# A change to a kernel

A Trainium2 kernel in raw Bass. Each change is traced through the code before it is run; then its result is given, and at the end why.

## The inputs

From the reference program:

~~~python
D_MODEL = 1024
BATCH = 1
SEQ = 256
DEPTH = 2
N_EVEN = (DEPTH + 1) // 2
N_ODD = DEPTH // 2
HEAD_DIM = 64
CONV_W = 3
A_W = D_MODEL // 2
B_W = D_MODEL - A_W
POOL_WINDOWS = (2, 4, 8, 16)
N_POOL = len(POOL_WINDOWS)
POOL_G = B_W // N_POOL
EV_IN_W = 3 * A_W + B_W
MIX_W = A_W + B_W
H_FOX = D_MODEL // (2 * HEAD_DIM)
H_MOBA = D_MODEL // (2 * HEAD_DIM)
H_ATT = H_FOX + H_MOBA
ATT_W = H_ATT * HEAD_DIM
OD_IN_W = 3 * ATT_W + H_FOX
ATTN_SCALE = HEAD_DIM ** -0.5
FOX_Q_BLOCK = 128
MOBA_BLOCK = 256
MOBA_TOPK = 3
MOBA_Q_CHUNK = 32
T5_BUCKETS = 32
T5_MAX_DIST = 128
FORGET_BIAS_INIT = 2.0
D_FF = 2816
RMS_EPS = 1e-6
GRID_W = 64
CTX_LEN = 256
N_MIXERS = 2
N_A = (DEPTH + 1) // 2
N_B = DEPTH // 2
MLA_HEADS = 8
QK_NOPE = 128
QK_ROPE = 64
V_DIM = 128
QK_DIM = QK_NOPE + QK_ROPE
Q_LORA = 384
KV_LORA = 256
ROPE_THETA = 10000.0
Q_BLOCK = 128
GM_CHUNK = 128
GM_GROUPS = 8
GM_HALF = 2 * D_MODEL
GM_GROUP_DIM = GM_HALF // GM_GROUPS
FFN_HIDDEN = 4 * D_MODEL
N_MOD = 6
def setup_inputs(seed=0):
    out = dict(first_inputs(seed))
    for name, value in second_inputs(seed + 1).items():
        if name != "x":
            out[name + "_2"] = value
    return out
def setup_inputs(seed=0):
    import zlib
    import numpy as np
    out = dict(_drawn_inputs(seed))
    spreads = {}
    factors = {'ffn_conv_b': 7.127,
     'ctx_2': 3.587,
     'norm_mix_g_2': 3.264,
     'mla_q_a_norm_2': 8.0,
     'mla_kv_a_norm_2': 8.0,
     'mla_q_norm_2': 8.0,
     'mla_k_norm_2': 8.0,
     'gm_ln_g_2': 5.544,
     'gm_ln_b_2': 24.295,
     'gm_bs_2': 5.722,
     'norm_ffn_g_2': 4.521}
    for name, (base, spread) in spreads.items():
        noise = np.random.default_rng([zlib.crc32(name.encode()), seed]).standard_normal(out[name].shape)
        drawn = base * np.exp(spread * noise) if base else spread * noise
        out[name] = jnp.asarray(drawn.astype(out[name].dtype))
    for name, factor in factors.items():
        out[name] = (out[name] * factor).astype(out[name].dtype)
    return out
~~~

## The kernel

This version passes the check below. Parts that the changes do not touch are left out, as marked.

~~~python
from contextlib import ExitStack
import concourse.bass as bass
from concourse import mybir
F32 = mybir.dt.float32
F32R = mybir.dt.float32r
ALU = mybir.AluOpType
ACT = mybir.ActivationFunctionType
AX = mybir.AxisListType
P = 128
S = 256
TT = S // P
D = 1024
# ... lines 13 to 16 left out
GMH = 2048
EPS = 1e-6
SLOTS = 4
# ... lines 20 to 30 left out
C_ID, C_U, C_MASK, C_TAB, C_COS, C_SIN = 0, 128, 384, 512, 576, 704
# ... lines 32 to 44 left out
class Aff:
    def __init__(self, c, reg=None, k=0):
        self.c, self.reg, self.k = c, reg, k
    def __add__(self, n):
        return Aff(self.c + n, self.reg, self.k)
    def __sub__(self, n):
        return self + (-n)
    def __mul__(self, n):
        return Aff(self.c * n, self.reg, self.k * n)
def val(x):
    if not isinstance(x, Aff):
        return x
    return x.c if x.reg is None else x.reg * x.k + x.c
def build(nc, I, out):
    ctx = ExitStack()
    with ctx:
# ... lines 61 to 70 left out
        side = sb("side", [P, SLOTS, 1024])
        acc = sb("acc", [P, 5, 1024])
# ... lines 73 to 75 left out
        st = sb("st", [P, 88])
# ... lines 77 to 83 left out
        rstd = sb("rstd", [P, 40])
        half = sb("half", [P, 8])
        rel = sb("rel", [33, 8])
        ps = [ctx.enter_context(nc.psum_tensor(f"ps{i}", [P, 512], F32)) for i in range(8)]
        ident = cst[:, C_ID:C_ID + P]
# ... lines 89 to 117 left out
        def add(src, kb, n, at=0):
            width.append(sum(k * m for _, k, m, _ in (src if isinstance(src, list) else [(0, kb, n, 0)])))
            straight[len(width) - 1] = src if isinstance(src, list) else [(src, kb, n, at)]
# ... lines 121 to 182 left out
        T_WO = len(width)
        for j in range(4):
            add(t_src(I["mla_wo_2"][0], 2), 2, D, j)
        T_RELU0 = add_paired(*relu_sources(0), R_STEPS)
        T_GMV = len(width)
        gm_w = I["gm_w_in_2"][0]
        gmv_v = kview(gm_w)
        for j in range(8):
            add(lambda j: gmv_v[:, 4 * (j % 2):4 * (j % 2) + 4, GMH + 512 * (j // 2):GMH + 512 * (j // 2) + 512],
                4, 512, j)
        GM_STEPS = GMH // 256
# ... lines 194 to 199 stand in the diff
        U_FFN1 = U_FFN0 + 16
        U_BC1 = U_FFN1 + 32
        U_RELU0 = U_BC1 + 3
        U_BC2 = U_RELU0 + 32
        U_GM = U_BC2 + 5
        U_BC3 = U_GM + 16
        raw_full = [sem(f"raw_full{i}") for i in range(SLOTS)]
        hi_done, lo_done, w_used = sem("hi_done"), sem("lo_done"), sem("w_used")
        side_full = [sem(f"side_full{i}") for i in range(SLOTS)]
        side_used = sem("side_used")
# ... lines 210 to 215 left out
        xhi_done, xn_ready = sem("xhi_done"), sem("xn_ready")
        acc_zero, ada_done, ada_ps, mod_step, mod_ready = (
            sem("acc_zero"), sem("ada_done"), sem("ada_ps"), sem("mod_step"), sem("mod_ready"))
# ... lines 219 to 232 left out
        GM = group("gm", "v", "mu", "sq", "rstd", "norm", "gain", "vn", "ws_in", "ws_ps", "ws", "bs_in", "u", "vs", "m_ps",
                   "t", "prod", "ahi", "a_ready")
        block = ctx.enter_context(nc.Block())
        NORM = {n: k for k, n in enumerate(
            ["ev", "ffn0", "od", "ffn1", "ctx", "lat", "relu0", "gm", "relu1"])}
        H_READY = {"ffn0": 0, "od": 2, "ffn1": 4, "final": 6, "lat": 8, "relu0": 10, "gm": 12, "relu1": 14, "out": 16}
        RSTD = {n: k for k, n in enumerate(
            ["ev", "ffn0", "od", "ffn1", "ctx", "final", "lat", "relu0", "gm", "relu1"])}
        RCOL = dict({n: 2 * k for n, k in NORM.items()}, final=18)
        RESIDUAL = {n: k for k, n in enumerate(["ffn0", "od", "ffn1", "final", "relu0", "gm", "relu1", "out"])}
        MOD_COUNT = {"ctx": 1, "lat": 1, "relu0": 2, "gm": 3, "relu1": 4}
        @block.sync
        def _(sp):
# ... lines 246 to 254 left out
            def load_gated(layer, base):
# ... lines 256 to 259 left out
                with sp.Fori(0, LOOP1 - LOOP0) as i:
# ... lines 261 to 263 left out
                    for m, (src, k, n) in enumerate(views):
# ... lines 265 to 270 left out
            def load_paired(f, w, base, steps, loop0, loop1):
# ... lines 272 to 274 left out
                with sp.Fori(0, (loop1 - loop0) // 2) as i:
# ... lines 276 to 280 left out
                    for m, (src, k, n) in enumerate(views):
# ... lines 282 to 312 left out
            for t in range(T_GMV, T_GM):
                load(t)
            load_paired(f_src(gm_w), t_src(I["gm_w_out_2"][0], 2), T_GM, GM_STEPS, 2, 6)
# ... lines 316 to 326 left out
        def _(act):
            def split(t):
                t = t if isinstance(t, Aff) else Aff(t)
                if t.c >= N_TILES:
                    return
                s, w = t.c % SLOTS, width[t.c]
                act.wait_ge(raw_full[s], val(Aff(landed[t.c], t.reg, t.k * 16 // SLOTS)))
                if t.c >= SLOTS:
                    act.wait_ge(w_used, val(t - (SLOTS - 1)))
                nc.scalar.activation(w_hi[s][:, 0:w], raw[s][:, 0:w], ACT.Copy).then_inc(hi_done, 1)
            act.dma_start(cst[:, :], I["consts"][:, 0:C_ALL]).then_inc(in_cst, 16)
            def squares(name, src):
                for t in range(TT):
# ... lines 340 to 347 left out
                    nc.scalar.activation(junk, src[:, t, :], ACT.Square, accum_out=st[:, c:c + 1]).then_inc(sq_done, 1)
            def gains(name, gain, shift=None):
                k = NORM[name]
# ... lines 351 to 354 left out
                for i in range(4):
                    act.wait_ge(xt_ps, 4 * k + i + 1)
                    for m in range(2):
                        b = 2 * i + m
                        if shift is None:
# ... lines 360 to 416 left out
            def gated(n, base):
                g = FFN[n]
                def step(j, par):
# ... lines 420 to 430 left out
                    nc.scalar.activation(a_hi[:, par * 512:par * 512 + 512], f_p, ACT.Copy).then_inc(g["ahi"], 1)
# ... lines 432 to 461 left out
            def at_exp(i):
                act.wait_ge(AT["max"], 2 * i + 2)
                src = at_s[:, i % 2, :] if i < FOX else ps[i % 2]
                for t, (c0, c1) in enumerate(SEG):
                    nc.scalar.activation(at_s[:, i % 2, c0:c1], src[:, c0:c1], ACT.Exp,
                                         bias=st[:, 32 + 4 * (i % 2) + t:33 + 4 * (i % 2) + t],
                                         accum_out=st[:, 34 + 4 * (i % 2) + t:35 + 4 * (i % 2) + t]).then_inc(AT["exp"], 1)
# ... lines 469 to 502 left out
            for t in range(KT):
                nc.scalar.activation(wk(KVL * t, KVL), kva[:, t, 0:KVL], ACT.Square, accum_out=st[:, 48 + t:49 + t]).then_inc(LA["lsq"], 1)
            for t in range(TT):
                nc.scalar.activation(wk(KT * KVL + QL * t, QL), cq[:, t, :], ACT.Square, accum_out=st[:, 52 + t:53 + t]).then_inc(LA["lsq"], 1)
            for t in range(KT):
                nc.scalar.activation(wk(KT * KVL + TT * QL + ROPE * t, ROPE), kva[:, t, KVL:], ACT.Square, accum_out=st[:, 64 + t:65 + t])\
# ... lines 509 to 524 left out
            def la_values(i):
# ... lines 526 to 529 left out
                for t in range(KT):
                    nc.scalar.activation(la_junk[:, NOPE * t:NOPE * t + NOPE], ps[t // 2][:, 256 * (t % 2):256 * (t % 2) + NOPE], ACT.Square,
                                         accum_out=st[:, 72 + t:73 + t]).then_inc(LA["a_sq"], 1)
                for t in range(TT):
                    nc.scalar.activation(la_junk[:, KT * NOPE + QKD * t:KT * NOPE + QKD * t + QKD], ps[2][:, QKD * t:QKD * t + QKD], ACT.Square,
                                         accum_out=st[:, 76 + t:77 + t]).then_inc(LA["a_sq"], 1)
# ... lines 536 to 545 left out
            for i in range(MH + 1):
# ... lines 547 to 551 left out
                if i < MH:
                    act.wait_ge(LA["max"], i + 1)
                    for t in range(TT):
                        nc.scalar.activation(la_p[:, t, :], ps[4 + t][:, :], ACT.Exp, scale=QKD ** -0.5,
                                             bias=st[:, 82 + t:83 + t], accum_out=st[:, 84 + t:85 + t]).then_inc(LA["exp"], 1)
# ... lines 557 to 564 left out
            def relu(n, base):
                g = RELU[n]
                def step(j, par):
                    f = j * 2 + (base - 1) if j.c else Aff(base)
                    act.wait_ge(w_used, val(f + 1))
                    nc.scalar.activation(r_r, ps[par][:, :], ACT.Relu).then_inc(g["relu"], 1)
                    split(f + 4)
                    act.wait_ge(g["sq"], val(j + 1))
                    nc.scalar.activation(a_hi[:, par * 512:par * 512 + 512], r_s[par], ACT.Copy).then_inc(g["ahi"], 1)
                    if j.c:
                        split(f + 5)
                for j in range(2):
                    step(Aff(j), j % 2)
                with act.Fori(0, 6) as i:
                    for m in range(2):
                        step(Aff(2 + m, i, 2), m)
                for j in range(14, R_STEPS):
                    step(Aff(j), j % 2)
            norm("relu0", h, lambda b: mod[:, 40 + b:41 + b], lambda b: mod[:, 32 + b:33 + b], late=T_RELU0 + 3)
            relu(0, T_RELU0)
            norm("gm", h, lambda b: mod[:, 24 + b:25 + b], lambda b: mod[:, 16 + b:17 + b], late=T_GMV + 3)
            gm_v = wk(0, 4096).rearrange("p (t d) -> p t d", t=TT)
# ... lines 587 to 596 stand in the diff
                    junk = ps[4 + c][:, :] if t else acc[:, 3 + c // 2, 512 * (c % 2):512 * (c % 2) + 512]
# ... lines 598 to 603 stand in the diff
                f = j * 2 + (T_GM - 1) if j.c else Aff(T_GM)
                act.wait_ge(w_used, val(f + 1))
                nc.scalar.activation(gm_u, ps[par][:, :], ACT.Gelu).then_inc(GM["u"], 1)
                split(f + 4)
                act.wait_ge(GM["prod"], val(j + 1))
                nc.scalar.activation(a_hi[:, par * 512:par * 512 + 512], gm_t[par], ACT.Copy).then_inc(GM["ahi"], 1)
                if j.c:
                    split(f + 5)
            act.wait_ge(GM["ws"], 2)
            for j in range(2):
                gm_step(Aff(j), j % 2)
            with act.Fori(0, 2) as i:
                for m in range(2):
                    gm_step(Aff(2 + m, i, 2), m)
            for j in range(6, GM_STEPS):
                gm_step(Aff(j), j % 2)
# ... lines 620 to 654 left out
        gm_v = wk(0, 4096).rearrange("p (t d) -> p t d", t=TT)
        gm_bs, gm_wst, gm_ws = wk(4096, 1024), wk(5120, 1024), wk(6144, 1024)
# ... lines 657 to 661 left out
        def _(dve):
            steps = [0]
            def chain(ins):
                steps[0] += 1
                ins.then_inc(dve_step, 1)
                dve.wait_ge(dve_step, steps[0])
            def split(t):
                t = t if isinstance(t, Aff) else Aff(t)
                if t.c >= N_TILES:
                    return
                s, w = t.c % SLOTS, width[t.c]
                dve.wait_ge(hi_done, val(t + 1))
                nc.vector.tensor_tensor(w_lo[s][:, 0:w], raw[s][:, 0:w], w_hi[s][:, 0:w].bitcast(F32), ALU.subtract)\
                    .then_inc(lo_done, 1)
            def scale(name, src):
                for t in range(TT):
                    dve.wait_ge(rstd_ready, 2 * RSTD[name] + t + 1)
                    c = RCOL[name] + t
                    nc.vector.tensor_scalar(hs[:, t, :], src[:, t, :], rstd[:, c:c + 1], None, ALU.mult).then_inc(hs_ready, 1)
            def take(name):
                k = NORM[name]
                for i in range(4):
# ... lines 684 to 686 left out
                    nc.vector.tensor_tensor(xn_lo3[:, 2 * i:2 * i + 2, :], xf[:, 2 * i:2 * i + 2, :],
                                            xn_hi3[:, 2 * i:2 * i + 2, :].bitcast(F32), ALU.subtract).then_inc(xn_ready, 1)
# ... lines 689 to 693 left out
            def residual(name, last, gate=None):
                for t in range(TT):
# ... lines 696 to 699 left out
                    for c in range(2):
                        hv = h[:, t, 512 * c:512 * c + 512]
                        part = ps[4 + 2 * t + c][:, :]
                        if gate is not None:
                            tmp = wk(6144 + 512 * c, 512)
                            chain(nc.vector.tensor_tensor(tmp, part, gate[:, 512 * c:512 * c + 512], ALU.mult))
# ... lines 706 to 708 left out
            def ada(s, slot, kb, also=None):
                s = s if isinstance(s, Aff) else Aff(s)
                tile = side[:, s.c % SLOTS, :]
                dve.wait_ge(side_full[s.c % SLOTS], val(Aff(16 * (s.c // SLOTS + 1), s.reg, s.k * 4)))
                if also is not None:
                    nc.vector.scalar_tensor_tensor(acc[:, also, :], tile, cs[:, bass.ds(val(kb + 8), 1)], acc[:, also, :],
                                                   ALU.mult, ALU.add)
                nc.vector.scalar_tensor_tensor(acc[:, slot, :], tile, cs[:, bass.ds(val(kb), 1)], acc[:, slot, :],
                                               ALU.mult, ALU.add).then_inc(side_used, 1)
# ... lines 718 to 720 left out
            def shift_cols(dst, sums, layer, comp):
                return nc.vector.tensor_tensor(mod[:, dst:dst + 8], sums, bias_cols(layer, comp), ALU.add)
            def gain_cols(dst, sums, layer, comp, g):
                chain(shift_cols(dst, sums, layer, comp))
                return nc.vector.scalar_tensor_tensor(mod[:, dst:dst + 8], mod[:, dst:dst + 8], 1.0, g, ALU.add, ALU.mult)
            def gate_rows(slot, banks, unit):
                dve.wait_ge(side_full[unit % SLOTS], 16 * (unit // SLOTS + 1))
                for c in range(2):
                    last = nc.vector.tensor_tensor(acc[:, slot, 512 * c:512 * c + 512], ps[banks[c]][:, :],
                                                   side[:, unit % SLOTS, 512 * c:512 * c + 512], ALU.add)
                last.then_inc(side_used, 1)
# ... lines 732 to 746 left out
            chain(nc.vector.tensor_tensor(ev_s0[:, :, 1:272], ev_u[:, :, 1:272], ev_u[:, :, 0:271], ALU.add))
            chain(nc.vector.tensor_tensor(ev_s1[:, :, 3:272], ev_s0[:, 1:4, 3:272], ev_s0[:, 1:4, 1:270], ALU.add))
            chain(nc.vector.tensor_tensor(ev_s0[:, 2:4, 7:272], ev_s1[:, 1:3, 7:272], ev_s1[:, 1:3, 3:268], ALU.add))
            chain(nc.vector.tensor_tensor(ev_s1[:, 2, 15:272], ev_s0[:, 3, 15:272], ev_s0[:, 3, 7:264], ALU.add))
            sums = [ev_s0[:, 0, :], ev_s1[:, 0, :], ev_s0[:, 2, :], ev_s1[:, 2, :]]
            for g in range(4):
                nc.vector.tensor_tensor(ev_p[:, g, 0:16], sums[g][:, 16:32], pool_tab[:, g, :], ALU.mult)
                last = nc.vector.scalar_tensor_tensor(ev_p[:, g, 16:S], sums[g][:, 32:272], 1.0 / (2 << g),
                                                      ev_u[:, g, 32:272], ALU.mult, ALU.subtract)
            chain(last)
            nc.vector.tensor_tensor(ev_p[:, :, 0:16], ev_p[:, :, 0:16], ev_u[:, :, 16:32], ALU.subtract).then_inc(EV["pool_ready"], 1)
            for m in range(2):
# ... lines 759 to 761 left out
                nc.vector.tensor_tensor(ev_cv[:, :, 2:258], ps[(3 + 3 * m) % 4][:, :].rearrange("p (b t) -> p b t", b=2),
                                        ev_c, ALU.mult).then_inc(EV["prod"], 1)
                split(t + 4)
                dve.wait_ge(EV["tap2"], 2 * m + 2)
                for tap, done in ((1, EV["tap1"]), (0, EV["conv"])):
                    for b in range(2):
                        av = ev_a[:, b * S:b * S + S]
                        nc.vector.scalar_tensor_tensor(av, ev_cv[:, b, tap:tap + S], col("ev_conv_w", 4 * tap + 2 * m + b),
                                                       av, ALU.mult, ALU.add).then_inc(done, 1)
# ... lines 771 to 777 left out
                nc.vector.tensor_tensor(ev_y, ps[(4 + 3 * m) % 4][:, :], ev_a, ALU.mult).then_inc(EV["y"], 1)
# ... lines 779 to 791 left out
            def gated(n, base):
                g = FFN[n]
                def step(j, par, units):
                    u = j * 4 + (base - 2) if j.c else Aff(base)
                    dve.wait_ge(g["a0"], val(j * 2 + 2))
                    for shift, done in ((1, g["tap"]), (2, g["conv"])):
                        for b in range(2):
                            av = f_a0[:, b, shift:S]
                            tap = 2 - shift
                            nc.vector.scalar_tensor_tensor(av, ps[0][:, b * S:b * S + S - shift],
                                                           vcol("ffn_conv_w", j * 2 + (n * 3 * FFB + tap * FFB + b)),
                                                           av, ALU.mult, ALU.add).then_inc(done, 1)
# ... lines 804 to 808 left out
                    nc.vector.tensor_tensor(f_p, ps[1][:, :], f_s, ALU.mult).then_inc(g["prod"], 1)
# ... lines 810 to 813 left out
                    if units:
                        kb = j - LOOP0
# ... lines 816 to 851 left out
            def at_scores(i):
# ... lines 853 to 865 left out
                for t, (c0, c1) in enumerate(SEG):
                    c = 32 + 4 * (i % 2) + t
                    nc.vector.tensor_reduce(st[:, c:c + 1], s[:, c0:c1], AX.X, ALU.max, negate=True).then_inc(AT["max"], 1)
# ... lines 869 to 875 left out
            nc.vector.scalar_tensor_tensor(zf[:, 1, :], zf[:, 2, :], 2.0, zf[:, 0, :], ALU.mult, ALU.subtract).then_inc(AT["nabs"], 1)
# ... lines 877 to 879 left out
            nc.vector.tensor_scalar(zf[:, 4, :], ps[6][:, 0:16], -1.0, None, ALU.mult).then_inc(AT["f"], 1)
            for j in range(8):
                split(T_QK + j + 4)
            dve.wait_ge(ada_ps, 1)
            g_mix = vec[:, ROW["norm_mix_g_2"]:ROW["norm_mix_g_2"] + 8]
            shift_cols(0, ps[7][:, 16:24], 0, 0)
            gain_cols(8, ps[7][:, 24:32], 0, 1, g_mix)
            shift_cols(16, ps[7][:, 0:8], 0, 0)
# ... lines 888 to 897 left out
            for i in range(HEADS):
                dve.wait_ge(AT["exp"], 2 * i + 2)
                c = 34 + 4 * (i % 2)
                nc.vector.reciprocal(st[:, 40:42], st[:, c:c + 2]).then_inc(AT["rec"], 1)
                dve.wait_ge(AT["rec"], i + 1)
                for t, (c0, c1) in enumerate(SEG):
                    nc.vector.tensor_scalar(at_s[:, i % 2, c0:c1], at_s[:, i % 2, c0:c1], st[:, 40 + t:41 + t], None, ALU.mult)\
# ... lines 905 to 917 left out
            dve.wait_ge(side_full[U_BC1 % SLOTS], 16 * (U_BC1 // SLOTS + 1))
            for t in range(TT):
                dve.wait_ge(rstd_ready, 2 * RSTD["final"] + t + 1)
                final = nc.vector.scalar_tensor_tensor(h[:, t, :], h[:, t, :], rstd[:, 18 + t:19 + t],
                                                       side[:, U_BC1 % SLOTS, :], ALU.mult, ALU.mult)
# ... lines 923 to 927 left out
            for t in range(KT):
                nc.vector.tensor_scalar(kva[:, t, 0:KVL], kva[:, t, 0:KVL], rstd[:, 20 + t:21 + t], None, ALU.mult)\
                    .then_inc(LA["lscaled"], 1)
            for t in range(TT):
                nc.vector.tensor_scalar(cq[:, t, :], cq[:, t, :], rstd[:, 24 + t:25 + t], None, ALU.mult).then_inc(LA["lscaled"], 1)
            dve.wait_ge(ada_ps, 2)
            g_ffn = vec[:, ROW["norm_ffn_g_2"]:ROW["norm_ffn_g_2"] + 8]
            shift_cols(32, ps[4][:, 0:8], 0, 3).then_inc(side_used, 1)
# ... lines 936 to 939 left out
            chain(nc.vector.tensor_tensor(la_kpe, kva[:, :, KVL:], pe_g[:, 1:2, :].to_broadcast([P, KT, ROPE]), ALU.mult))
            def turn(x):
                v = [y.rearrange("p t (a s c) -> p t a s c", a=2, s=2) for y in (x, la_rot, sin)]
                for s in range(2):
                    last = nc.vector.tensor_tensor(v[1][:, :, :, s, :], v[0][:, :, :, 1 - s, :], v[2][:, :, :, s, :], ALU.mult)
                chain(last)
                chain(nc.vector.tensor_tensor(x, x, cos, ALU.mult))
                return nc.vector.tensor_tensor(x, x, la_rot, ALU.add)
            chain(turn(la_kpe[:, TT:KT, :]))
# ... lines 949 to 955 left out
            def la_normed(i):
                dve.wait_ge(LA["a_rstd"], i + 1)
                for m in range(2):
                    kv2 = ps[m][:, :].rearrange("p (t d) -> p t d", t=2)
                    r = rstd[:, 28 + 2 * m:30 + 2 * m].unsqueeze(2).to_broadcast([P, 2, NOPE])
                    nc.vector.tensor_tensor(la_kn[:, 2 * m:2 * m + 2, 0:NOPE], kv2[:, :, 0:NOPE], r, ALU.mult)
                nc.vector.tensor_tensor(la_kn[:, :, NOPE:], la_kpe, rstd[:, 28:32].unsqueeze(2).to_broadcast([P, KT, ROPE]),
                                        ALU.mult).then_inc(LA["kn"], 1)
                for t in range(TT):
                    last = nc.vector.tensor_scalar(la_qn[:, t, :], ps[2][:, QKD * t:QKD * t + QKD], rstd[:, 32 + t:33 + t],
                                                   None, ALU.mult)
                chain(last)
                qpe = la_qn[:, :, NOPE:]
                chain(nc.vector.tensor_tensor(qpe, qpe, pe_g[:, 0:1, :].to_broadcast([P, TT, ROPE]), ALU.mult))
# ... lines 970 to 972 left out
            for i in range(MH + 1):
# ... lines 974 to 976 left out
                if i < MH:
                    dve.wait_ge(LA["s_ps"], i + 1)
                    for t in range(TT):
                        last = nc.vector.tensor_reduce(st[:, 80 + t:81 + t], ps[4 + t][:, :], AX.X, ALU.max, negate=True)
                    chain(last)
                    nc.vector.tensor_scalar(st[:, 82:84], st[:, 80:82], QKD ** -0.5, None, ALU.mult).then_inc(LA["max"], 1)
# ... lines 983 to 988 left out
                if i < MH:
                    dve.wait_ge(LA["exp"], 2 * i + 2)
                    nc.vector.reciprocal(st[:, 86:88], st[:, 84:86]).then_inc(LA["rec"], 1)
                    dve.wait_ge(LA["rec"], i + 1)
                    for t in range(TT):
                        nc.vector.tensor_scalar(la_p[:, t, :], la_p[:, t, :], st[:, 86 + t:87 + t], None, ALU.mult)\
# ... lines 995 to 1000 left out
            def relu(n, base):
                g = RELU[n]
                def step(j, par, units):
                    f = j * 2 + (base - 1) if j.c else Aff(base)
                    dve.wait_ge(g["relu"], val(j + 1))
                    nc.vector.tensor_tensor(r_s[par], r_r, r_r, ALU.mult).then_inc(g["sq"], 1)
                    split(f + 4)
                    dve.wait_ge(g["ahi"], val(j + 1))
                    c = slice(par * 512, par * 512 + 512)
                    nc.vector.tensor_tensor(a_lo[:, c], r_s[par], a_hi[:, c].bitcast(F32), ALU.subtract).then_inc(g["a_ready"], 1)
                    if units:
                        kb = j - 2
                        for c in range(4):
                            ada(kb * 4 + (U_RELU0 + c), c, kb)
# ... lines 1015 to 1020 left out
                else:
                    dve.wait_ge(ada_ps, 6)
                    gate_rows(1, (2, 3), U_BC3)
                with dve.Fori(0, 4) as i:
                    for m in range(2):
                        step(Aff(2 + m, i, 2), m, n == 0)
                with dve.Fori(0, 2) as i:
                    for m in range(2):
                        step(Aff(10 + m, i, 2), m, False)
                for j in range(14, R_STEPS):
                    step(Aff(j), j % 2, False)
            norm("relu0", h, late=T_RELU0 + 3)
            relu(0, T_RELU0)
            residual("gm", T_GMV - 1, acc[:, 4, :])
            dve.wait_ge(ada_ps, 3)
# ... lines 1036 to 1050 stand in the diff
            nc.vector.tensor_scalar(st[:, 58:60], st[:, 56:58], -1.0 / GMH, None, ALU.mult).then_inc(GM["mu"], 1)
            dve.wait_ge(GM["mu"], 1)
            dve.wait_ge(GM["sq"], 8)
# ... lines 1054 to 1075 stand in the diff
                                        gm_bs[:, bass.ds(val(j * P), P)].unsqueeze(1).to_broadcast([P, 4, P]), ALU.add)\
                    .then_inc(GM["t"], 1)
                if more:
                    gm_slice(j + 1)
                split(f + 4)
                dve.wait_ge(GM["t"], val(j + 1))
                dve.wait_ge(GM["u"], val(j + 1))
                nc.vector.tensor_tensor(gm_t[par], gm_t[par], gm_u, ALU.mult).then_inc(GM["prod"], 1)
# ... lines 1084 to 1104 stand in the diff
            norm("relu1", h, late=T_RELU1 + 3)
            relu(1, T_RELU1)
            residual("out", N_TILES - 1, acc[:, 1, :])
        @block.tensor
        def _(pe):
            def parts(s, c, n):
                return w_hi[s][:, c:c + n], w_lo[s][:, c:c + n]
            def f_tile(t, bank, fresh=None):
                t = t if isinstance(t, Aff) else Aff(t)
                pe.wait_ge(lo_done, val(t + 1))
                for b in range(2):
                    o = ps[bank][:, b * S:b * S + S]
                    for k in range(KB):
                        if fresh is not None and b == 0 and k % 2 == 0:
                            pe.wait_ge(xn_ready, 4 * NORM[fresh] + k // 2 + 1)
# ... lines 1120 to 1124 left out
            def t_tile(t, blocks, first, last, x=(a_hi3, a_lo3), free=True, bank0=4, n=D, done=None, ends=False, fresh=None):
                t = t if isinstance(t, Aff) else Aff(t)
                pe.wait_ge(lo_done, val(t + 1))
                cuts = [(c, min(512, n - c)) for c in range(0, n, 512)]
                order = [(m, tt) for m in range(len(blocks)) for tt in range(TT)]
                if ends:
                    order.sort(key=lambda step: step[1])
                for at, (m, tt) in enumerate(order):
                    k = blocks[m]
                    if fresh is not None and tt == 0 and k % 2 == 0:
                        pe.wait_ge(xn_ready, 4 * NORM[fresh] + k // 2 + 1)
                    xh, xl = (y[:, k, tt * P:tt * P + P] for y in x)
                    begin, end = first and m == 0, last and m == len(blocks) - 1
                    for x_part, w_part in ((xh, 0), (xh, 1), (xl, 0)):
                        for c, (c0, cn) in enumerate(cuts):
                            w = parts(t.c % SLOTS, m * n + c0, cn)[w_part]
                            o = ps[bank0 + len(cuts) * tt + c][:, 0:cn]
                            ins = nc.tensor.matmul(o, x_part, w, start=begin and x_part is xh and w_part == 0,
                                                   stop=end and x_part is xl)
                    if ends and at == len(blocks) - 1:
                        ins.then_inc(tok0_done, 1)
                if free:
                    ins.then_inc(w_used, 1)
                elif done is not None:
                    ins.then_inc(done, 1)
            def norm(name):
                k = NORM[name]
                for t in range(TT):
                    pe.wait_ge(hs_ready, 2 * k + t + 1)
                    for b in range(KB):
                        c = (b % 2) * S + t * P
                        last = nc.tensor.transpose(ps[b // 2][:, c:c + P], hs[:, t, b * P:b * P + P], ident)
                        if t == TT - 1 and b % 2 == 1:
                            last.then_inc(xt_ps, 1)
            def columns(slot, bank, c0):
                for b in range(8):
                    last = nc.tensor.matmul(ps[bank][:, c0 + b:c0 + b + 1], acc[:, slot, b * P:b * P + P], ones[:, 0:1],
                                            start=True, stop=True)
                return last
# ... lines 1164 to 1171 left out
            for r in range(ROW_TILES):
                n = min(P, N_ROWS - r * P)
                last = nc.tensor.transpose(ps[4][:, r * P:r * P + n], stage[0:n, r, :], ident[0:n, 0:n])
            last.then_inc(vec_ps, 1)
            free = {4: (EV["pool"], 1), 5: (EV["pool"], 2), 6: (EV["gate"], 1), 7: (EV["prod"], 1)}
            for m in range(8):
                if m in free:
                    pe.wait_ge(*free[m])
                f_tile(T_EV + m, m % 4, fresh="ev" if m == 0 else None)
# ... lines 1181 to 1191 left out
            for j in range(4):
                if j < 3:
                    pe.wait_ge(EV["a_ready"], j + 1)
                t_tile(T_EVO + j, (2 * j, 2 * j + 1), j == 0, j == 3, ends=j == 3)
# ... lines 1196 to 1200 left out
            def gated(n, base):
                g = FFN[n]
                def f_step(j):
# ... lines 1204 to 1206 left out
                    f_tile(u, 0, fresh=f"ffn{n}" if j.c == 0 else None)
# ... lines 1208 to 1210 left out
                def t_step(j, par, first=False, last=False):
                    pe.wait_ge(g["a_ready"], val(j + 1))
                    w = j * 4 + (base + 4) if j.c < G_STEPS - 1 else Aff(base + 4 * G_STEPS - 2)
                    t_tile(w, (2 * par,), first, False)
                    t_tile(w + 1, (2 * par + 1,), False, last, ends=last)
# ... lines 1216 to 1233 left out
            pe.wait_ge(xn_ready, 4 * NORM["od"] + 4)
# ... lines 1235 to 1249 left out
            pe.wait_ge(side_used, U_FFN1)
            for c in range(4):
                last = columns(c, 7, 8 * c)
            last.then_inc(ada_ps, 1)
# ... lines 1254 to 1281 left out
            for j in range(4):
                t_tile(T_V + j, (2 * j, 2 * j + 1), j == 0, j == 3, x=(xn_hi3, xn_lo3))
            pe.wait_ge(AT["v_sb"], 4)
            for i in range(HEADS):
                pe.wait_ge(AT["p"], 2 * i + 2)
                pv = at_s[:, i % 2, :]
                for b in range(3):
                    last = nc.tensor.transpose(ps[2 + i % 2][:, b * P:b * P + P], pv[:, b * P:b * P + P], ident)
# ... lines 1290 to 1300 left out
            for j in range(4):
                t_tile(T_ODO + j, (2 * j, 2 * j + 1), j == 0, j == 3, ends=j == 3)
            norm("ffn1")
            gated(1, T_FFN1)
            xn = (xn_hi3, xn_lo3)
            kv_tile = dict(x=xn, n=KVL + ROPE)
            pe.wait_ge(xn_ready, 4 * NORM["ctx"] + 4)
            t_tile(T_LA, range(4), True, False, free=False, bank0=0, **kv_tile)
            t_tile(T_LA + 1, range(4, 8), False, True, free=False, bank0=0, done=LA["a_ps"], **kv_tile)
            pe.wait_ge(LA["kv_sb"], 2)
            norm("lat")
            t_tile(T_LA, range(4), True, False, bank0=6, fresh="lat", **kv_tile)
            t_tile(T_LA + 1, range(4, 8), False, True, bank0=6, fresh="lat", **kv_tile)
            t_tile(T_LA + 2, range(4), True, False, x=xn, bank0=4, n=QL)
            t_tile(T_LA + 3, range(4, 8), False, True, x=xn, bank0=4, n=QL)
            pe.wait_ge(side_used, U_BC1)
# ... lines 1317 to 1319 left out
            columns(1, 4, 0)
            columns(2, 4, 8).then_inc(ada_ps, 1)
            pe.wait_ge(LA["lscaled"], 6)
            for b in range(2):
                for t in range(KT):
                    nc.tensor.transpose(ps[6 + b][:, t * P:t * P + P], kva[:, t, b * P:b * P + P], ident)
            for b in range(3):
                if b == 2:
                    pe.wait_ge(mod_ready, 2)
                for t in range(TT):
                    c = S * (b % 2) + t * P
                    last = nc.tensor.transpose(ps[5 - b // 2][:, c:c + P], cq[:, t, b * P:b * P + P], ident)
# ... lines 1332 to 1352 left out
            def la_transpose(i):
                pe.wait_ge(LA["kn"], i + 1)
                for t in range(KT):
                    nc.tensor.transpose(ps[3][:, t * P:t * P + P], la_kn[:, t, 0:NOPE], ident)
                    nc.tensor.transpose(ps[0][0:ROPE, t * P:t * P + P], la_kn[:, t, NOPE:], ident)
                pe.wait_ge(LA["qpe"], i + 1)
                for t in range(TT):
                    nc.tensor.transpose(ps[1][:, t * P:t * P + P], la_qn[:, t, 0:NOPE], ident)
                    last = nc.tensor.transpose(ps[1][0:ROPE, S + t * P:S + t * P + P], la_qn[:, t, NOPE:], ident)
# ... lines 1362 to 1372 left out
            def la_weights(i):
# ... lines 1374 to 1376 left out
                for k in range(KT):
                    for t in range(TT):
                        c = (k % 2) * S + t * P
                        last = nc.tensor.transpose(ps[6 + k // 2][:, c:c + P], la_p[:, t, k * P:k * P + P], ident)
# ... lines 1381 to 1402 left out
            for j in range(4):
                t_tile(T_WO + j, (2 * j, 2 * j + 1), j == 0, j == 3, ends=j == 3)
            def relu(n, base):
                g = RELU[n]
                def f_step(j, par):
                    if j.c >= 2:
                        pe.wait_ge(g["relu"], val(j - 1))
                    f_tile(j * 2 + (base - 1) if j.c else Aff(base), par, fresh=f"relu{n}" if j.c == 0 else None)
                def t_step(j, par, first=False, last=False):
                    pe.wait_ge(g["a_ready"], val(j + 1))
                    w = j * 2 + (base + 2) if j.c < R_STEPS - 1 else Aff(base + 2 * R_STEPS - 1)
                    t_tile(w, (2 * par, 2 * par + 1), first, last, ends=last)
                f_step(Aff(0), 0)
                f_step(Aff(1), 1)
                if n == 1:
                    rows(1, (2, 3)).then_inc(ada_ps, 1)
                t_step(Aff(0), 0, first=True)
                with pe.Fori(0, 6) as i:
                    for m in range(2):
                        j = Aff(2 + m, i, 2)
                        f_step(j, m)
                        t_step(j - 1, 1 - m)
                for j in range(14, R_STEPS):
                    f_step(Aff(j), j % 2)
                    t_step(Aff(j - 1), (j - 1) % 2)
                t_step(Aff(R_STEPS - 1), 1, last=True)
            norm("relu0")
# ... lines 1430 to 1449 stand in the diff
                f_tile(j * 2 + (T_GM - 1) if j.c else Aff(T_GM), par)
            def gm_mix(j, par):
                pe.wait_ge(GM["vs"], val(j + 1))
                if j.c >= 2:
                    pe.wait_ge(GM["t"], val(j - 1))
                for b in range(2):
                    for t in range(TT):
                        c = (2 * b + t) * P
                        last = nc.tensor.matmul(ps[2 + par][:, c:c + P], gm_vs[:, t, b * P:b * P + P],
                                                gm_wst[:, bass.ds(val(j * P), P)], start=True, stop=True)
                last.then_inc(GM["m_ps"], 1)
            def gm_t_step(j, par, first=False, last=False):
# ... lines 1462 to 1468 stand in the diff
            gm_mix(Aff(1), 1)
            gm_t_step(Aff(0), 0, first=True)
            with pe.Fori(0, 2) as i:
                for m in range(2):
                    j = Aff(2 + m, i, 2)
                    gm_u(j, m)
                    gm_mix(j, m)
                    gm_t_step(j - 1, 1 - m)
            for j in range(6, GM_STEPS):
                gm_u(Aff(j), j % 2)
                gm_mix(Aff(j), j % 2)
                gm_t_step(Aff(j - 1), (j - 1) % 2)
            gm_t_step(Aff(GM_STEPS - 1), 1, last=True)
            pe.wait_ge(side_used, U_BC3)
            columns(0, 3, 0).then_inc(ada_ps, 1)
# ... lines 1484 to 1486 left out
        def _(pool):
            done = [0]
            def chain(ins):
                done[0] += 1
                ins.then_inc(pool_step, 1)
                pool.wait_ge(pool_step, done[0])
            def root(c0, n, parts):
                at = c0
                for c, m, count in parts:
                    chain(nc.gpsimd.tensor_scalar(rs[:, at:at + m], st[:, c:c + m], 1.0 / count, EPS, ALU.mult, ALU.add))
                    at += m
                return nc.gpsimd.tensor_tensor(rstd[:, c0:c0 + n], rs[:, c0:c0 + n], half[:, 0:n], ALU.pow)
# ... lines 1499 to 1503 left out
            def side_load(s, src, free=None):
                s = s if isinstance(s, Aff) else Aff(s)
                if s.c >= SLOTS:
                    pool.wait_ge(side_used, val(s - (SLOTS - 1)) if free is None else free)
                pool.dma_start(side[:, s.c % SLOTS, :], src).then_inc(side_full[s.c % SLOTS], 16)
            def ada_view(layer, comp, kb):
                v = I["ada_w_2"][layer].rearrange("(k p) (c n) -> p k c n", p=P, c=6)
                return v[:, bass.ds(val(kb), 1), comp, :].rearrange("p k n -> p (k n)")
            def side_loop(u0, layer, comp0, n_comp, trips):
                per = SLOTS // n_comp
                with pool.Fori(0, trips) as i:
                    for m in range(SLOTS):
                        s = Aff(u0 + SLOTS + m, i, SLOTS)
                        pool.wait_ge(side_used, val(s - (SLOTS - 1)))
                        kb = pool.snap(val(Aff(per + m // n_comp, i, per)))
                        pool.dma_start(side[:, s.c % SLOTS, :], ada_view(layer, comp0 + m % n_comp, kb))\
                            .then_inc(side_full[s.c % SLOTS], 16)
# ... lines 1521 to 1523 left out
            chain(nc.gpsimd.memset(rel[:, :], 1.0))
# ... lines 1525 to 1544 left out
            for t, (c0, c1) in enumerate(SEG):
# ... lines 1546 to 1552 left out
            pool.wait_ge(xt_ps, 4 * NORM["ffn1"] + 4)
# ... lines 1554 to 1565 left out
            for i in range(MH):
                pool.wait_ge(LA["a_sq"], 6 * i + 6)
                chain(nc.gpsimd.tensor_tensor(rs[:, 28:32], st[:, 72:76], st[:, 64:68], ALU.add))
                chain(nc.gpsimd.tensor_scalar(rs[:, 28:32], rs[:, 28:32], 1.0 / QKD, EPS, ALU.mult, ALU.add))
                chain(nc.gpsimd.tensor_scalar(rs[:, 32:34], st[:, 76:78], 1.0 / QKD, EPS, ALU.mult, ALU.add))
                nc.gpsimd.tensor_tensor(rstd[:, 28:34], rs[:, 28:34], half[:, 0:6], ALU.pow).then_inc(LA["a_rstd"], 1)
# ... lines 1572 to 1575 left out
            side_load(U_BC2, bias_row(1, 2))
            for c, name in enumerate(("gm_ln_g_2", "gm_ln_b_2")):
                side_load(U_BC2 + 1 + c, I[name][0, 0:1024].partition_broadcast(P))
            pool.wait_ge(h_ready, H_READY["gm"] + 2)
            pool.dma_start(gm_ws.rearrange("p (g q) -> p g q", g=8), I["gm_ws_2"][0].rearrange("g p q -> p g q")).then_inc(GM["ws_in"], 16)
            row_rstd("gm")
            for c, name in enumerate(("gm_ln_g_2", "gm_ln_b_2")):
                side_load(U_BC2 + 3 + c, I[name][0, 1024:2048].partition_broadcast(P))
            pool.wait_ge(mod_ready, 3)
            nc.gpsimd.memset(acc[:, 0:2, :], 0.0).then_inc(acc_zero, 1)
            pool.wait_ge(xn_ready, 4 * NORM["gm"] + 4)
            pool.dma_start(gm_bs, I["gm_bs_2"][0].rearrange("g p -> (g p)").partition_broadcast(P)).then_inc(GM["bs_in"], 16)
            pool.wait_ge(GM["norm"], 1)
            root(36, 2, [(60, 2, GMH)]).then_inc(GM["rstd"], 1)
            for c in range(SLOTS):
                side_load(U_GM + c, ada_view(1, 4 + c % 2, c // 2))
            side_loop(U_GM, 1, 4, 2, 3)
# ... lines 1593 to 1652 left out
~~~

## The check

Each version is built for the chip and then run in the instruction-level simulator with its race detector on. The run must end, and the outputs must be finite and agree with the reference within bounds. A version can fail by a data race, a semaphore race, a deadlock, NaN or inf, wrong values, a read of memory that it has not written, or a refusal by the build. The simulator fills memory that was never written with NaN and refuses most reads of bytes that still belong to an earlier tile. The race detector takes semaphore waits and drains, with what follows from them, as order. Queue order serves between TensorE's matmuls and transposes, except in the row-tile case below; on another engine it does not order a compute instruction's write after an earlier compute instruction's read, whatever the distance. It also counts as data races, when nothing orders them, two engines on one PSUM bank and 32-partition quadrant, reads included; two matmuls from different row tiles of one tiling mode into one bank and quadrant; and two Pool instructions in which different Q7 cores both read or both write the same 16 partitions, the cores being counted from each operand's start partition. A wait on an engine's compute instruction covers its earlier compute instructions. Most reads of SBUF or PSUM bytes last written under another tensor's name are refused, padding included.

## Change 1, to the kernel above

~~~diff
--- before.py
+++ after.py
@@ -194,6 +194,7 @@
         T_GM = add_paired(f_src(gm_w), t_src(I["gm_w_out_2"][0], 2), GM_STEPS)
         T_RELU1 = add_paired(*relu_sources(1), R_STEPS)
         N_TILES = len(width)
+        GM_BANK = [6, 0, 2, 4]
         LOOP0, LOOP1 = 2, 10
         TRIPS = (LOOP1 - LOOP0) // 2
         U_FFN0 = 0
@@ -587,10 +588,11 @@
             for c in range(4):
                 act.wait_ge(w_used, T_GMV + 2 * c + 2)
                 for t in range(TT):
-                    nc.scalar.activation(gm_v[:, t, 512 * c:512 * c + 512], ps[2 * c + t][:, :], ACT.Gelu,
+                    nc.scalar.activation(gm_v[:, t, 512 * c:512 * c + 512], ps[GM_BANK[c] + t][:, :], ACT.Gelu,
                                          accum_out=st[:, 48 + 4 * t + c:49 + 4 * t + c]).then_inc(GM["v"], 1)
-                split(T_GMV + 2 * c + 4)
-                split(T_GMV + 2 * c + 5)
+                if c < 3:
+                    split(T_GMV + 2 * c + 4)
+                    split(T_GMV + 2 * c + 5)
             for t in range(TT):
                 act.wait_ge(GM["mu"], 1)
                 for c in range(4):
@@ -598,6 +600,8 @@
                     nc.scalar.activation(junk, gm_v[:, t, 512 * c:512 * c + 512], ACT.Square,
                                          bias=st[:, 58 + t:59 + t], accum_out=st[:, 64 + 4 * t + c:65 + 4 * t + c])\
                         .then_inc(GM["sq"], 1)
+            split(T_GMV + 10)
+            split(T_GMV + 11)
             gm_u = wk(6144, 512)
             gm_t = [acc[:, 4, 512 * m:512 * m + 512] for m in range(2)]
             def gm_step(j, par):
@@ -1036,15 +1040,17 @@
             g_mix1 = vec[:, ROW["norm_mix_g_2"] + 8:ROW["norm_mix_g_2"] + 16]
             g_ffn1 = vec[:, ROW["norm_ffn_g_2"] + 8:ROW["norm_ffn_g_2"] + 16]
             shift_cols(16, ps[3][:, 0:8], 1, 0)
+            shift_cols(32, ps[3][:, 16:24], 1, 3)
             gain_cols(24, ps[3][:, 8:16], 1, 1, g_mix1).then_inc(mod_ready, 1)
             norm("gm", h, late=T_GMV + 3)
             dve.wait_ge(ada_ps, 4)
-            shift_cols(32, ps[6][:, 0:8], 1, 3)
             gate_rows(2, (4, 5), U_BC2)
+            split(T_GMV + 4)
+            split(T_GMV + 5)
             dve.wait_ge(GM["ws_ps"], 1)
             for c in range(2):
-                nc.vector.tensor_copy(gm_wst[:, 512 * c:512 * c + 512], ps[c][:, :]).then_inc(GM["ws"], 1)
-            for j in range(8):
+                nc.vector.tensor_copy(gm_wst[:, 512 * c:512 * c + 512], ps[2 + c][:, :]).then_inc(GM["ws"], 1)
+            for j in range(2, 6):
                 split(T_GMV + j + 4)
             dve.wait_ge(GM["v"], 8)
             chain(nc.vector.tensor_reduce(st[:, 56:58], st[:, 48:56].rearrange("p (t c) -> p t c", t=TT), AX.X, ALU.add))
@@ -1054,22 +1060,30 @@
             nc.vector.tensor_reduce(st[:, 60:62], st[:, 64:72].rearrange("p (t c) -> p t c", t=TT), AX.X, ALU.add)\
                 .then_inc(GM["norm"], 1)
             dve.wait_ge(GM["rstd"], 1)
-            def gm_norm(c):
-                vv = [gm_v[:, t, 1024 * c:1024 * c + 1024] for t in range(TT)]
+            def gm_norm(q):
+                vv = [gm_v[:, t, 512 * q:512 * q + 512] for t in range(TT)]
+                units = [U_BC2 + 1 + 2 * (q // 2) + m for m in range(2)]
+                gain, shift = (side[:, u % SLOTS, 512 * (q % 2):512 * (q % 2) + 512] for u in units)
+                for u in units:
+                    dve.wait_ge(side_full[u % SLOTS], 16 * (u // SLOTS + 1))
                 for t in range(TT):
-                    last = nc.vector.tensor_scalar(vv[t], vv[t], st[:, 58 + t:59 + t], rstd[:, 36 + t:37 + t], ALU.add, ALU.mult)
-                chain(last)
-                for m, op in enumerate((ALU.mult, ALU.add)):
-                    u = U_BC2 + 1 + 2 * c + m
-                    dve.wait_ge(side_full[u % SLOTS], 16 * (u // SLOTS + 1))
-                    for t in range(TT):
-                        last = nc.vector.tensor_tensor(vv[t], vv[t], side[:, u % SLOTS, :], op)
+                    last = nc.vector.scalar_tensor_tensor(vv[t], vv[t], st[:, 58 + t:59 + t], gain, ALU.add, ALU.mult)
+                if q % 2:
                     last.then_inc(side_used, 1)
-                    dve.wait_ge(side_used, u + 1)
+                    dve.wait_ge(side_used, units[0] + 1)
+                else:
+                    chain(last)
+                for t in range(TT):
+                    last = nc.vector.scalar_tensor_tensor(vv[t], vv[t], rstd[:, 36 + t:37 + t], shift, ALU.mult, ALU.add)
+                if q % 2:
+                    last.then_inc(side_used, 1)
+                    dve.wait_ge(side_used, units[1] + 1)
+                else:
+                    chain(last)
             gm_norm(0)
             def gm_slice(j):
                 return nc.vector.tensor_copy(gm_vs, gm_v[:, :, bass.ds(val(j * 256), 256)]).then_inc(GM["vs"], 1)
-            def gm_step(j, par, more=True):
+            def gm_step(j, par, blocks=(), more=True):
                 f = j * 2 + (T_GM - 1) if j.c else Aff(T_GM)
                 dve.wait_ge(GM["m_ps"], val(j + 1))
                 nc.vector.tensor_tensor(gm_t[par].rearrange("p (b q) -> p b q", b=4), ps[2 + par][:, :].rearrange("p (b q) -> p b q", b=4),
@@ -1084,21 +1098,26 @@
                 dve.wait_ge(GM["ahi"], val(j + 1))
                 c = slice(par * 512, par * 512 + 512)
                 nc.vector.tensor_tensor(a_lo[:, c], gm_t[par], a_hi[:, c].bitcast(F32), ALU.subtract).then_inc(GM["a_ready"], 1)
-                for c in range(2):
-                    ada(j * 2 + (U_GM + c), c, j)
+                for kb in blocks:
+                    for c in range(2):
+                        ada(kb * 2 + (U_GM + c), c, kb)
                 if j.c:
                     split(f + 5)
             gm_slice(Aff(0))
+            split(T_GMV + 10)
+            split(T_GMV + 11)
+            dve.wait_ge(GM["bs_in"], 16)
+            gm_step(Aff(0), 0)
             gm_norm(1)
-            dve.wait_ge(GM["bs_in"], 16)
+            gm_step(Aff(1), 1)
+            gm_norm(2)
+            gm_norm(3)
             dve.wait_ge(acc_zero, 4)
-            for j in range(2):
-                gm_step(Aff(j), j % 2)
             with dve.Fori(0, 2) as i:
                 for m in range(2):
-                    gm_step(Aff(2 + m, i, 2), m)
+                    gm_step(Aff(2 + m, i, 2), m, (Aff(m, i, 2),))
             for j in range(6, GM_STEPS):
-                gm_step(Aff(j), j % 2, j + 1 < GM_STEPS)
+                gm_step(Aff(j), j % 2, [Aff(2 * j - 8), Aff(2 * j - 7)], j + 1 < GM_STEPS)
             residual("relu1", T_RELU1 - 1, acc[:, 2, :])
             dve.wait_ge(ada_ps, 5)
             gain_cols(40, ps[3][:, 0:8], 1, 4, g_ffn1).then_inc(mod_ready, 1)
@@ -1430,20 +1449,23 @@
             relu(0, T_RELU0)
             pe.wait_ge(side_used, U_BC2)
             columns(0, 3, 0)
-            columns(1, 3, 8).then_inc(ada_ps, 1)
+            columns(1, 3, 8)
+            columns(3, 3, 16).then_inc(ada_ps, 1)
             norm("gm")
-            columns(3, 6, 0)
             rows(2, (4, 5)).then_inc(ada_ps, 1)
-            pe.wait_ge(GM["ws_in"], 16)
-            pe.wait_ge(xn_ready, 4 * NORM["gm"] + 4)
-            for g in range(8):
-                last = nc.tensor.transpose(ps[g // 4][:, (g % 4) * P:(g % 4) * P + P], gm_ws[:, g * P:g * P + P], ident)
-            last.then_inc(GM["ws_ps"], 1)
-            pe.wait_ge(GM["ws"], 2)
-            pe.wait_ge(side_used, U_BC2 + 1)
             for c in range(4):
+                if c == 3:
+                    pe.wait_ge(side_used, U_BC2 + 1)
+                if c == 2:
+                    pe.wait_ge(GM["ws"], 2)
                 for m in range(2):
-                    t_tile(T_GMV + 2 * c + m, range(4 * m, 4 * m + 4), m == 0, m == 1, x=xn, bank0=2 * c, n=512)
+                    t_tile(T_GMV + 2 * c + m, range(4 * m, 4 * m + 4), m == 0, m == 1, x=xn, bank0=GM_BANK[c], n=512,
+                           fresh="gm" if c == 0 else None)
+                if c == 0:
+                    pe.wait_ge(GM["ws_in"], 16)
+                    for g in range(8):
+                        last = nc.tensor.transpose(ps[2 + g // 4][:, (g % 4) * P:(g % 4) * P + P], gm_ws[:, g * P:g * P + P], ident)
+                    last.then_inc(GM["ws_ps"], 1)
             def gm_u(j, par):
                 if j.c >= 2:
                     pe.wait_ge(GM["u"], val(j - 1))
@@ -1462,7 +1484,7 @@
                 pe.wait_ge(GM["a_ready"], val(j + 1))
                 w = j * 2 + (T_GM + 2) if j.c < GM_STEPS - 1 else Aff(T_GM + 2 * GM_STEPS - 1)
                 t_tile(w, (2 * par, 2 * par + 1), first, last, ends=last)
-            pe.wait_ge(GM["v"], 2)
+            pe.wait_ge(GM["v"], 4)
             gm_u(Aff(0), 0)
             gm_u(Aff(1), 1)
             gm_mix(Aff(0), 0)
~~~

### Trace

1. Hunks in order.
- `GM_BANK = [6, 0, 2, 4]` is new.
- ACT: Gelu reads `ps[GM_BANK[c] + t]`. The splits of T_GMV+10 and +11 move from c=3 to after the squares.
- DVE: `shift_cols(32, ps[3][:, 16:24], 1, 3)` moves ahead of `norm("gm")` and leaves bank 6. Splits +4, +5 come before the `ws` copies, which read banks 2, 3. Splits +6 to +9 follow, and +10, +11 come after `gm_slice(0)`.
- `gm_norm` works on quarters of 512 with two fused ops and is interleaved with steps 0 and 1. The `ada` calls move to steps 2 to 7.
- PE: `columns(3, 3, 16)` comes early. The c=0 tiles take `fresh="gm"` and precede the ws transposes. The waits move, and `GM["v"]` 4 replaces 2.

2. Bank 3 and `mod`. Could `norm("gm")` on PE overwrite bank 3 before DVE reads columns 16:24? PE waits `hs_ready`, which DVE raises in `scale`, after both shifts and `gain_cols`. Slot 3 of `acc` is complete, since `pe.wait_ge(side_used, U_BC2)` precedes all three `columns`. `mod[:, 32:40]` was ACT's `relu0` bias. That norm ended through the xn hand-over long before `ada_ps` reached 3, and the next reader is `relu1`, gated by `mod_ready` 4, which follows on DVE. `ada_ps` counts stay 3 for columns, 4 for `rows(2)`, then 5.

3. `acc[:, 3]` as ACT junk. ACT writes it after `GM["mu"]` 1, which DVE raises after `ada_ps` 3, so PE's read of slot 3 is finished. The removed `columns(3, 6, 0)` leaves no wait behind.

4. First tiles, c=0, banks 6 and 7. Their last reader is DVE's `residual("gm", ...)`. That precedes `hs_ready`, which PE waited for in `norm("gm")`. `t_tile` with n=512 has one cut, so tt=0 uses bank 6 and tt=1 bank 7. With `fresh`, tt=0 comes first within each k, and k=0, 2, 4, 6 wait for xn_ready base+1 to base+4. Both token halves of a k pair share one increment in `take`, whose slice `2 * i:2 * i + 2` covers whole blocks. After c=0, xn is complete and later tiles need no fresh wait.

5. Does ACT's earlier Gelu write `wk(0, 4096)` while norm data still lives there? ACT waits `w_used` T_GMV+2, which follows the base+4 wait on PE. Every transpose of `hs` and every DVE `take` is therefore ordered before it, wherever those buffers sit.

6. ws transposes into banks 2, 3. ACT's gains read banks 0 to 3 and feed xn. Base+4 has passed on PE before the transposes, so the gains are done. `ws_in` 16 covers `gm_ws`. DVE copies `ps[2 + c]` after `ws_ps` 1. The c=2 tiles wait `GM["ws"]` 2, which protects those banks. The c=1 tiles use banks 0, 1, already drained of gains.

7. c=3, banks 4, 5. `rows(2, (4, 5))` filled them and `gate_rows` reads them, raising `side_used` to U_BC2+1. PE waits for exactly that at c=3. Closed.

8. The split chain as a possible deadlock:
- ACT after c=0 (w_used T_GMV+2) splits +4, +5, needing w_used T_GMV+1 and +2.
- DVE splits +4, +5, then waits `ws_ps`. PE raises that after c=0 without needing DVE's copies.
- PE c=1 uses +2, +3, already split through `late=T_GMV+3`. ACT then splits +6, +7.
- PE c=2 needs ws 2 and lo +4, +5, all earlier on DVE. ACT then splits +8, +9 with w_used up to T_GMV+6.
- DVE's `range(2, 6)` takes +6 to +9, which feeds c=3 and `gm_u(0)`, `gm_u(1)` (T_GM = T_GMV+8, and T_GMV+9).
- GM v reaches 8, then mu, then the squares, then ACT's +10, +11 with w_used T_GMV+7 and +8, met at c=3. DVE's +10, +11 follow `gm_slice(0)`.
- Both engines keep ascending order, so the `hi_done` and `lo_done` counts match tile numbers. The next split in both is T_GM+4. No cycle appears.

9. `gm_u(0)` into bank 0 and `gm_u(1)` into bank 1. They held c=1, and the v counts are c=0: 2, c=1: 4. `pe.wait_ge(GM["v"], 4)` covers both reads. `gm_mix(0)` into bank 2 waits `GM["vs"]` 1, which DVE issues after v 8, so c=2 is read.

10. ACT squares with t=1 write junk into ps[4..7], which ACT itself read as c=3 and c=0. Same-engine order would not suffice, but `GM["mu"]` follows DVE's v 8, so the reads are complete. PE's first write there, `gm_t_step(0)`, waits `a_ready` 1, after DVE's `sq` 8 wait.

11. `gm_norm` arithmetic: (v − mean)·gain, then ·rstd + shift. This equals the former (v − mean)·rstd·gain + shift. q=0, 1 use units U_BC2+1, +2 with side columns 0 and 512; q=2, 3 use U_BC2+3, +4. The in-place second pass waits through `chain` or `side_used`, so the same-engine stale read that the Trainium skill describes for VectorE is excluded. Operands are SBUF, start at partition 0, and the scalars are [P, 1].

12. `side_used` counts. After `gate_rows`: U_BC2+1. q=1 raises it to +2 and +3, waiting `units[0] + 1` = +2 and `units[1] + 1` = +3. q=3 gives +4 and +5 = U_GM. Steps 0 and 1 have `blocks=()`, so nothing slips between. Even quarters do not release, and odd quarters release after both halves are read. Pool's U_BC2+4 load needs U_BC2+1; U_GM+2 needs U_BC2+4, given by q=3 before any ada. No cycle.

13. Slices against quarters. `gm_step(0)` issues slice 1 (256:512), inside q=0. `gm_norm(1)` precedes `gm_step(1)`, which issues slice 2 (512:768). Step 2 issues slice 3 (768:1024), and q=2, 3 are done before slice 4. Each write of `gm_vs` in `gm_step` follows `m_ps` j+1, so the previous mix has read it. `gm_bs` is guarded by `bs_in` 16 ahead of step 0.

14. Ada units. In the loop kb = m + 2i gives 0 to 3; j=6 gives 4, 5; j=7 gives 6, 7. Units run U_GM to U_GM+15 in order, and the register factor 2·2·4 = 16 matches one use per slot per trip. The final `side_used` is U_BC3, as PE expects. `acc_zero` 4 precedes the first ada.

15. Weighing. Every moved access has a printed wait, and counts and arithmetic agree. The riskiest new access is `gm_u(0)` writing bank 0 while ACT is still in Gelu, closed by `pe.wait_ge(GM["v"], 4)`. The norm helpers' bodies are partly left out, and nothing printed depends on an odd form of them. The forecast is a pass.

Verdict before the run: it passes the check (chance of passing: 90 in 100).

### Result

The version failed with a data race.

~~~text
RaceCondition: Single-core race (core 0)
READ(acc) without proper synchronization with prior op WRITE(acc) which is DVE instruction #979, but this READ is only synchronized with DVE instructions through #977.
Prior Instruction I-3527 : DVE TensorScalarPtr wait:S[side_full0]>=400 out=[dt.float32@acc_set:[[5120, 128], [1, 1024]]] in=[dt.float32@side_set:[[4096, 128], [1, 1024]], dt.float32@cs_set+4:[[16, 128], [1, 1]], dt.float32@acc_set:[[5120, 128], [1, 1024]]] op0=AluOpType.mult reverse0=False op1=AluOpType.add reverse1=False apply_transpose=False is_tensor_scalar_addr=False is_scalar_tensor_tensor=True is_tensor_tensor_scan=False negate_second_output=False  update:S[side_used]++1
Current Instruction I-3531 : DVE TensorScalarPtr wait:S[side_full2]>=400 out=[dt.float32@acc_set:[[5120, 128], [1, 1024]]] in=[dt.float32@side_set+2048:[[4096, 128], [1, 1024]], dt.float32@cs_set+5:[[16, 128], [1, 1]], dt.float32@acc_set:[[5120, 128], [1, 1024]]] op0=AluOpType.mult reverse0=False op1=AluOpType.add reverse1=False apply_transpose=False is_tensor_scalar_addr=False is_scalar_tensor_tensor=True is_tensor_tensor_scan=False negate_second_output=False  update:S[side_used]++1
~~~

## Trying a fix

The prior write is `ada` of unit 96 (`side_full0` >= 400, `cs` column 4): kb 4, slot 0 of `acc`. The current read is unit 98 (`side_full2`, column 5): kb 5, same slot. `U_GM` is 88, so both run in step 6, whose list `[Aff(2 * j - 8), Aff(2 * j - 7)]` brings two blocks. Between them stand only unit 97 and waits on `side_full`, which Pool's DMAs raise; DVE is known complete only through #977, short of #979. Formerly one block ran per step, and the next step's wait on `GM["t"]` covered it. Step 7 repeats the slip with kb 6 and 7, for both slots. A DVE wait between blocks is needed: `side_used` reaches `U_GM + 2 * kb` exactly when the earlier blocks are finished. Placed in the block loop, it serves both steps.

~~~diff
--- before.py
+++ after.py
@@ -1100,4 +1100,6 @@
                 nc.vector.tensor_tensor(a_lo[:, c], gm_t[par], a_hi[:, c].bitcast(F32), ALU.subtract).then_inc(GM["a_ready"], 1)
                 for kb in blocks:
+                    if kb.reg is None:
+                        dve.wait_ge(side_used, val(kb * 2 + U_GM))
                     for c in range(2):
                         ada(kb * 2 + (U_GM + c), c, kb)
~~~

Kb 5 waits for 98, raised by unit 97, and kb 7 for 102, raised by unit 101; both slots are then complete. Kb 4 and 6 wait for 96 and 100, already issued by earlier steps, so no deadlock arises. DVE raises every printed `side_used` increment, in unit order. The looped steps keep their `GM["t"]` wait and need no register arithmetic. What remains is a later fault in the tail hidden by this one, which the printed counts do not suggest. Chance of passing: 93 in 100.

The patched version passed the check.

The run bears out that completed DVE order between blocks of one step was what was missing; it did not test steps 6 and 7 separately, and the patched version was not run on a chip. The patch cures the fault and keeps the change. It gives up the overlap of one block's last `ada` with the next block's first. Waiting inside `for c in range(2)` for `U_GM + 2 * kb + c - 1` would serve too.

## Why change 1 failed

The message and the check's statement give the rule: DVE queue order alone does not order a read after a write. Before the change, in the `gm_step` steps, a wait on a later DVE instruction came between two uses of a slot. The Trainium skill's VectorE page measured that hazard but says one intervening DVE op removes it; slot 1's `ada` intervenes, so likely only the checker objects.

The trace in hindsight. Step 14 is where the fault was missed. It recorded "j=6 gives 4, 5; j=7 gives 6, 7" and checked only unit numbers, register factors, `side_used` and `acc_zero`. It assumed that units in order meant accumulations in order, though `ada` prints `acc[:, slot, :]` as both input and output. Subtracting would have shown the gap: `side_full` of unit s proves `side_used` at s−3, hence units to s−4, while the same slot was last written by unit s−2. Step 11 applied the same-engine stale read to `gm_norm`, but the trace did not carry it to `ada`.

Step 15's "Every moved access has a printed wait" is therefore false. Two other counts hold when recomputed: U_GM+2 needs `side_used` U_BC2+4, and the loop's factor is 16.

To carry over. When a change puts several read-modify-write accumulations of one buffer into a step that had one, find the wait that covers the previous write of the same slot; a wait for freshly loaded input may cover only the units whose release that load itself waited for.
